# A change to a kernel

A Trainium2 kernel in raw Bass. Each change is traced through the code before it is run; then its result is given, and at the end why.

## The inputs

From the reference program:

~~~python
D_MODEL = 1024
BATCH = 1
SEQ = 256
DEPTH = 2
HEAD_DIM = 64
N_HEADS_A = 4
N_HEADS_B = 4
N_HEADS_C = 4
N_HEADS_D = 4
N_KV_D = 2
DIFF_DIM = HEAD_DIM // 2
IDX_HEADS = 8
IDX_DIM = 64
TOPK_MAX = 256
WINDOW = 128
BLOCK = 128
D_FF = 4 * D_MODEL
D_PLE = 256
ROPE_THETA = 10000.0
EPS = 1e-6
NEG_INF = -1e30
MIX_WIDTH = (N_HEADS_A + N_HEADS_B + N_HEADS_C + N_HEADS_D) * HEAD_DIM
SPLIT_WIDTHS = (
    N_HEADS_A * HEAD_DIM, N_HEADS_A * HEAD_DIM, N_HEADS_A * HEAD_DIM,
    IDX_HEADS * IDX_DIM, IDX_DIM, IDX_HEADS,
    N_HEADS_B * HEAD_DIM, N_HEADS_B * HEAD_DIM, N_HEADS_B * HEAD_DIM,
    N_HEADS_B,
    N_HEADS_C * HEAD_DIM, N_HEADS_C * HEAD_DIM, N_HEADS_C * HEAD_DIM,
    N_HEADS_D * HEAD_DIM, N_KV_D * HEAD_DIM, N_KV_D * HEAD_DIM,
)
D_IN = sum(SPLIT_WIDTHS)
ATTN_GROUPS = ((128, 1), (512, 4), (2048, 16))
N_GROUPS = len(ATTN_GROUPS)
HEADS_PER_GROUP = 6
N_ATTN_HEADS = N_GROUPS * HEADS_PER_GROUP
ATTN_WIDTH = N_ATTN_HEADS * HEAD_DIM
def setup_inputs(seed=0):
    out = dict(first_inputs(seed))
    for name, value in second_inputs(seed + 1).items():
        if name != "x":
            out[name + "_2"] = value
    return out
def setup_inputs(seed=0):
    import zlib
    import numpy as np
    out = dict(_drawn_inputs(seed))
    spreads = {}
    factors = {'lambda_q2': 5.467,
     'diff_subln': 2.851,
     'norm_pre_mlp': 2.765,
     'norm_post_mlp': 2.983,
     'rel_bias_2': 8.0,
     'b_in_2': 8.0,
     'sinks': 4.735}
    for name, (base, spread) in spreads.items():
        noise = np.random.default_rng([zlib.crc32(name.encode()), seed]).standard_normal(out[name].shape)
        drawn = base * np.exp(spread * noise) if base else spread * noise
        out[name] = __import__('jax').numpy.asarray(drawn.astype(out[name].dtype))
    for name, factor in factors.items():
        out[name] = (out[name] * factor).astype(out[name].dtype)
    return out
~~~

## The kernel

This version passes the check below. Parts that the changes do not touch are left out, as marked.

~~~python
import math
from contextlib import ExitStack
import numpy as np
import concourse.bass as bass
from concourse import mybir
F32 = mybir.dt.float32
F32R = mybir.dt.float32r
BF16 = mybir.dt.bfloat16
I32 = mybir.dt.int32
ALU = mybir.AluOpType
ACT = mybir.ActivationFunctionType
AX = mybir.AxisListType
P = 128
DM = 1024
S = 256
# ... lines 16 to 54 left out
T_QK, T_JOB, T_MIX, T_N2, T_P, T_MLP, T_PX, TS1 = 4, 11, 30, 34, 38, 40, 56, 60
T2_QK, T2_JOB, T2_RET, T2_YA, T2_YB, T2_M, T2_FX, T2_FFN, TS2 = 4, 13, 31, 39, 42, 50, 54, 58, 80
JOBS1 = [("B", 0, 0), ("A", 0, 0), ("B", 1, 0), ("C", 0, 0), ("C", 1, 0), ("C", 0, 1), ("C", 1, 1),
         ("A", 1, 0), ("D", 0, 0), ("D", 1, 0)]
Q_TURN_C, Q_TURN_D = 1, 5
# ... lines 60 to 63 left out
def job_banks(jobs, q):
    if jobs is JOBS2:
        return sum(2 * (m + 1) for _, m, _ in jobs[:q])
    between = 2 * (q >= Q_TURN_C) + 2 * (q >= Q_TURN_D)
    return sum(m + 1 for _, m, _ in jobs[:q]) + between
def job_end(jobs, q):
    return job_banks(jobs, q) + (2 if jobs is JOBS2 else 1) * (jobs[q][1] + 1)
# ... lines 71 to 90 left out
    def __init__(self, sem, per, credit=0, step=1):
        self.sem, self.per, self.credit, self.step = sem, per, credit, step
    def at(self, blk, layer, k):
        base = self.credit + (DEPTH * self.per[0] if blk else 0)
        return layer * (self.per[blk] * self.step) + (k + base) * self.step
# ... lines 96 to 130 left out
def program(nc, a, out):
    bias_rows = nc.dram_tensor("bias_rows", (18, P, 512), F32, kind="Internal").ap()
    with ExitStack() as ctx:
# ... lines 134 to 174 left out
        PR = room(12952, 2, 4, S)
        PT = room(15000, 2, TILES, 512)
# ... lines 177 to 237 left out
        T = psum("T", [P, 2, 512])
        A = psum("A", [P, 2, 512])
# ... lines 240 to 246 left out
        s_t = Tally(sem("s_t"), (TS1, TS2))
        s_thi = Tally(sem("s_thi"), (TS1 - 26, TS2 - 35))
        s_tfree = Tally(sem("s_tfree"), (TS1, TS2), credit=2)
# ... lines 250 to 266 left out
        s_log = Tally(sem("s_log"), (len(JOBS1), len(JOBS2)))
        s_nm = Tally(sem("s_nm"), (len(JOBS1), len(JOBS2)))
        s_exp = Tally(sem("s_exp"), (len(JOBS1), len(JOBS2)), credit=2)
        s_pv = Tally(sem("s_pv"), (len(JOBS1), len(JOBS2)))
        s_o = Tally(sem("s_o"), (len(JOBS1), len(JOBS2)), credit=2)
# ... lines 272 to 329 left out
        def _(sp):
            def slot_free(blk, L, u):
                if u >= RAW:
                    sp.wait_ge(*part_done(blk, L, 0, u - RAW, s_lo, s_lo1))
                elif L:
                    sp.wait_ge(*part_done(blk, L - 1, 0, u - RAW + (UNITS2 if blk else UNITS1), s_lo, s_lo1))
                elif blk:
# ... lines 337 to 454 left out
        def landed(blk, L, i, c):
            o, slot = i + c // RAW, c % RAW
            k = o + 1
            if blk and c >= V_FFN:
                if slot < 2:
                    k = o + 2
                elif c >= UNITS2 - 2:
# ... lines 462 to 479 left out
        def heads_out(q):
            return T[:, (T2_JOB + job_end(JOBS2, q)) % 2, 0:P]
# ... lines 482 to 498 left out
        def _(pe):
# ... lines 500 to 542 left out
            def transposes(blk, L, i, t, blocks):
                pe.wait_ge(s_tfree.sem, s_tfree.at(blk, L, 2 * i + t - 1))
                for n, src in enumerate(blocks):
                    tr = nc.tensor.transpose(T[:, t % 2, n * P:(n + 1) * P], src, ident[:])
                tr.then_inc(s_t.sem, 1)
# ... lines 548 to 555 left out
            def first_chunk(blk, L, c, t, x, group=0):
                for m in range(TILES):
                    for k in range(2):
                        pe.wait_ge(s_tfree.sem, s_tfree.at(blk, L, t + 2 * m + k + 1))
# ... lines 560 to 568 left out
            def job_outputs(blk, L, q, jobs, t0):
                kind, m, x = jobs[q]
                pe.wait_ge(s_tfree.sem, s_tfree.at(blk, L, t0 + job_end(jobs, q)))
                if jobs is JOBS1 and q == 0:
                    pe.wait_ge(s_evac.sem, s_evac.at(0, L, CH1))
                pe.wait_ge(s_o.sem, s_o.at(blk, L, q - 1))
                if kind == "E":
                    for h in range(2):
                        for g in range(3):
                            for kt in range(m + 1):
                                mm = nc.tensor.matmul(heads_out(q)[:, h * HD:(h + 1) * HD],
                                                      PT2[m][:, h, kt, g * P:(g + 1) * P],
                                                      ZV[:, kt, (g * HG + 2 * x + h) * HD:][:, 0:HD],
                                                      start=g == 0 and kt == 0, stop=g == 2 and kt == m)
                    mm.then_inc(s_pv.sem, 1)
                    return
                for u in range(4):
                    for kt in range(m + 1):
                        col = {"A": A_V + u * HD, "B": B_V + u * HD, "D": D_V + u // 2 * HD,
                               "C": C_V + (2 * (u // 2) + x) * HD}[kind]
                        mm = nc.tensor.matmul(A[:, q % 2, u * HD:(u + 1) * HD], PT[:, q % 2, kt, u * P:(u + 1) * P],
                                              Z[:, kt, col:col + HD], start=kt == 0, stop=kt == m)
                mm.then_inc(s_pv.sem, 1)
            def job_turn(blk, L, q, jobs, t0, probs):
                kind, m, _ = jobs[q]
                pe.wait_ge(s_exp.sem, s_exp.at(blk, L, q + 1))
                for kt in range(m + 1):
                    t = t0 + job_banks(jobs, q) + kt
                    transposes(blk, L, 0, t, [probs[:, q % 2, u, kt * P:(kt + 1) * P] for u in range(4)])
            def pair_turn(L, q, kt):
# ... lines 599 to 601 left out
                for h in range(2):
                    t = T2_JOB + job_banks(JOBS2, q) + 2 * kt + h
                    transposes(1, L, 0, t, [PR2[m][:, h, g, kt * P:(kt + 1) * P] for g in range(3)])
            pe.sem_inc(s_used.sem, s_used.credit)
            def logits1(L, q):
                kind, m, x = JOBS1[q]
                n = (m + 1) * P
                rows = slice(m * P, (m + 1) * P)
                if kind == "A":
                    pe.wait_ge(s_am.sem, s_am.at(0, L, m + 1))
                if kind in "CD":
                    q0 = Q_TURN_C if kind == "C" else Q_TURN_D
                    pe.wait_ge(s_tfree.sem, s_tfree.at(0, L, T_JOB + job_banks(JOBS1, q0)))
                if kind == "B":
# ... lines 616 to 618 left out
                for u in range(4):
                    if kind == "C":
                        qb, kb = 13 + u // 2, 15 + u // 2
                        part = slice(32 * (2 * x + u % 2), 32 * (2 * x + u % 2) + 32)
                    else:
                        qb, kb = {"A": (5 + u // 2, 7 + u // 2), "B": (9 + u // 2, 11 + u // 2),
                                  "D": (17 + u // 2, 19 + u // 2)}[kind]
# ... lines 626 to 631 left out
                for u in range(4):
                    if kind == "A":
                        mm = onto(u, 0, n, identb[:], amask[:, m, 0:n], True)
                        continue
                    if kind == "B":
                        for kt in range(m + 1):
                            onto(u, kt * P, n, LF[:, 4, kt, u:u + 1].to_broadcast([P, P]), tri[:, kt, kt * P:n], False)
                    if kind == "D" and m == 1:
# ... lines 640 to 642 left out
            def logits2(L, q):
                _, m, j = JOBS2[q]
# ... lines 645 to 653 left out
            def run_jobs(blk, L, jobs, t0, logits, probs, beside=None):
                for q in range(len(jobs) + 2):
                    if beside:
                        beside(q, False)
                    if q < len(jobs):
                        logits(L, q)
                    if beside:
                        beside(q, True)
                    if 1 <= q <= len(jobs):
                        job_turn(blk, L, q - 1, jobs, t0, probs)
                    if q >= 2:
                        job_outputs(blk, L, q - 2, jobs, t0)
# ... lines 666 to 671 left out
            for L in range(DEPTH):
# ... lines 673 to 696 left out
                pe.wait_ge(s_tfree.sem, s_tfree.at(0, L, T_QK + 3))
# ... lines 698 to 709 left out
                pe.wait_ge(s_tfree.sem, s_tfree.at(0, L, T_JOB))
                pe.wait_ge(s_evac.sem, s_evac.at(0, L, 5))
                pe.wait_ge(s_rl.sem, s_rl.at(0, L, 3))
                def beside(q, logits_made):
                    if not logits_made:
                        if q == Q_TURN_D + 1:
                            pe.wait_ge(s_prope.sem, s_prope.at(0, L, 4))
                            pe.wait_ge(s_tfree.sem, s_tfree.at(0, L, T_JOB + job_end(JOBS1, Q_TURN_D - 1)))
                            turn_qk(T_JOB - T_QK + job_banks(JOBS1, Q_TURN_D) - 2, zb(D_Q), zb(D_Q + P), db(P), db(2 * P))
                    elif q == 0:
                        w_in_unit(6, 0, LAST1)
                        pe.wait_ge(s_evac.sem, s_evac.at(0, L, 6))
                    elif q == Q_TURN_C + 1:
                        pe.wait_ge(s_prope.sem, s_prope.at(0, L, 2))
                        pe.wait_ge(s_tfree.sem, s_tfree.at(0, L, T_JOB + job_end(JOBS1, Q_TURN_C - 1)))
                        turn_qk(T_JOB - T_QK + job_banks(JOBS1, Q_TURN_C) - 2, zb(C_Q), zb(C_Q + P), zb(C_K), zb(C_K + P))
                        w_in_unit(6, 1, LAST1)
                        pe.wait_ge(s_tfree.sem, s_tfree.at(0, L, T_JOB + job_banks(JOBS1, Q_TURN_C)))
                    elif q == Q_TURN_D + 1:
                        pe.wait_ge(s_tfree.sem, s_tfree.at(0, L, T_JOB + job_banks(JOBS1, Q_TURN_D)))
                run_jobs(0, L, JOBS1, T_JOB, logits1, PR, beside)
                pe.wait_ge(s_o.sem, s_o.at(0, L, len(JOBS1)))
                turn(0, L, 0, T_MIX, Z[:, :, MIX0:MIX0 + DM], UK)
                pe.wait_ge(s_tfree.sem, s_tfree.at(0, L, T_MIX + 2))
# ... lines 734 to 737 left out
                pe.wait_ge(s_tfree.sem, s_tfree.at(0, L, T_N2))
# ... lines 739 to 742 left out
                def down(i, c, first, t):
                    pe.wait_ge(s_tfree.sem, s_tfree.at(0, L, 2 * i + t))
# ... lines 745 to 757 left out
                pe.wait_ge(s_tfree.sem, s_tfree.at(0, L, T_MLP + 16))
# ... lines 759 to 767 left out
            for L in range(DEPTH):
# ... lines 769 to 787 left out
                def ret_unit(u):
                    if u == 0:
                        pe.wait_ge(s_tfree.sem, s_tfree.at(1, L, T2_JOB))
                    elif u % 2 == 0:
# ... lines 792 to 795 left out
                for q in range(len(JOBS2) + 2):
# ... lines 797 to 800 left out
                    if 1 <= q <= len(JOBS2):
                        for kt in range(JOBS2[q - 1][1] + 1):
                            pair_turn(L, q - 1, kt)
                    if q + 1 < ATT_UNITS:
                        ret_unit(q + 1)
                def scores(h):
                    for kt in range(TILES):
                        for b in range(2):
                            o = A[:, h % 2, 0:S] if kt == 0 else A[:, h % 2, S:S + P]
                            mm = nc.tensor.matmul(o, QTR[:, 8 + 2 * h + b, kt * P:(kt + 1) * P],
                                                  QTR[:, 2 * h + b, kt * P:S], start=b == 0, stop=b == 1)
                    mm.then_inc(s_sc.sem, 1)
                def outputs(h):
                    v = lambda kt: VR[:, kt, h * RDV:(h + 1) * RDV]
# ... lines 815 to 823 left out
                pe.wait_ge(s_tfree.sem, s_tfree.at(1, L, T2_RET + 4))
# ... lines 825 to 829 left out
                pe.wait_ge(s_tfree.sem, s_tfree.at(1, L, T2_YA))
# ... lines 831 to 857 left out
                pe.wait_ge(s_tfree.sem, s_tfree.at(1, L, T2_M))
# ... lines 859 to 866 left out
                pe.wait_ge(s_tfree.sem, s_tfree.at(1, L, T2_M + 2))
# ... lines 868 to 871 left out
                pe.wait_ge(s_tfree.sem, s_tfree.at(1, L, T2_FX))
# ... lines 873 to 876 left out
                def down2(i, c, first, t):
                    pe.wait_ge(s_tfree.sem, s_tfree.at(1, L, 2 * i + t))
# ... lines 879 to 881 left out
                second_chunk(1, L, V_FFN + 2, lambda: inner_turn2(0, 0))
                down2(0, V_FFN + 4, True, T2_FFN + 2)
                inner_turn2(0, 1)
                with pe.Fori(0, FJ - 2) as i:
                    chunk(1, L, i, V_FFN + 6, 0)
                    down2(i, V_FFN + 8, False, T2_FFN + 4)
                    inner_turn2(i, 2)
                pe.wait_ge(s_tfree.sem, s_tfree.at(1, L, T2_FFN + 2 * FJ))
                last_columns(1, L, V_FFN + 42, MH, ML, 0, 2, (1, 2), lambda: turn_ahead(1, L, TS2, 2))
        @block.scalar
        def _(act):
            def act_(out_, in_, func, **kw):
                return nc.scalar.activation(out_, in_, func, **kw)
            def hi(blk, L, i, c):
                n, slot = size(blk, c), c % RAW
                act.wait_ge(s_raw[slot].sem, landed(blk, L, i, c))
                if (blk, L) != (0, 0) or c >= 2 * PARTS:
                    act.wait_ge(s_used.sem, s_used.at(blk, L, 4 * i + before(blk, L, c) + 1))
                act_(weights(blk, c, n)[0], raw[:, slot, 0:n], ACT.Copy).then_inc(part_sem(blk, c, s_hi, s_hi1), 1)
            def his(blk, L, i, *cs):
                for c in cs:
                    hi(blk, L, i, c)
            def turn_hi(blk, L, i, t, n, dst, per=2, gain=None):
                for b in range(0, n, per):
                    tt = t + b // per
                    act.wait_ge(s_t.sem, s_t.at(blk, L, 2 * i + tt + 1))
                    k = min(per, n - b)
                    src = T[:, tt % 2, 0:k * S].rearrange("p (k s) -> p k s", s=S)
                    if gain is None:
                        ins = act_(dst[:, b:b + k, :], src, ACT.Copy)
                    else:
                        for kk in range(k):
                            ins = act_(dst[:, b + kk, :], src[:, kk, :], ACT.Copy, scale=gain[:, b + kk:b + kk + 1])
                    ins.then_inc(s_thi.sem, 1)
            def row_hi(blk, L, t, m, gain=None):
                for b in range(2):
                    tt = t + 2 * m + b
                    act.wait_ge(s_t.sem, s_t.at(blk, L, tt + 1))
                    src = T[:, tt % 2, :].rearrange("p (k s) -> p k s", s=P)
                    dst = XH[:, UK * b:UK * b + UK, m * P:(m + 1) * P]
                    if gain is None:
                        ins = act_(dst, src, ACT.Copy)
                    else:
                        for k in range(UK):
                            ins = act_(dst[:, k, :], src[:, k, :], ACT.Copy, scale=gain[:, UK * b + k:UK * b + k + 1])
                    ins.then_inc(s_thi.sem, 1)
            def turn_copy(blk, L, t, n, dst):
                for b in range(0, n, 2):
                    tt = t + b // 2
                    act.wait_ge(s_t.sem, s_t.at(blk, L, tt + 1))
                    k = min(2, n - b)
                    act_(dst[:, b:b + k, :], T[:, tt % 2, 0:k * S].rearrange("p (k s) -> p k s", s=S),
                         ACT.Copy).then_inc(s_tfree.sem, 1)
            def root(blk, L, k, norm, n, m=0):
                act.wait_ge(s_ms.sem, s_ms.at(blk, L, k))
                act_(stat[:, 1, norm, m:m + n], stat[:, 0, norm, m:m + n], ACT.Sqrt).then_inc(s_sd.sem, 1)
            def exps(blk, L, q, jobs, probs):
                kind, m, _ = jobs[q]
                n = (m + 1) * P
                act.wait_ge(s_nm.sem, s_nm.at(blk, L, q + 1))
                if kind == "D":
                    act_(es[:, q, :], ds_[:, q, :], ACT.Exp)
                for u in range(4):
# ... lines 945 to 950 stand in the diff
                for h in range(2):
                    ins = act_(PR2[m][:, h], PR2[m][:, h], ACT.Exp, bias=nm[:, q, h:h + 1], scale=SCALE["E"],
                               accum_out=ls[:, q, h:h + 1])
                ins.then_inc(s_exp.sem, 1)
            def pair_copies(L, q):
                m = JOBS2[q][1]
                for kt in range(m + 1):
                    for h in range(2):
                        t = T2_JOB + job_banks(JOBS2, q) + 2 * kt + h
                        act.wait_ge(s_t.sem, s_t.at(1, L, t + 1))
                        act_(PT2[m][:, h, kt], T[:, t % 2, 0:384], ACT.Copy).then_inc(s_tfree.sem, 1)
            act.sem_inc(s_exp.sem, s_exp.credit)
            act.wait_ge(s_pre, 1)
            row_hi(0, 0, 0, 0, pre[:, 0, 0])
            hi(0, 0, 0, 0)
            act.wait_ge(s_ang, 1)
            act_(cosd[:], sind[:], ACT.Sin, scale=0.5)
            act.drain()
            act_(sind[:], sind[:], ACT.Sin).then_inc(s_sin, 1)
            hi(0, 0, 0, 1)
            row_hi(0, 0, 0, 1, pre[:, 0, 0])
            for L in range(DEPTH):
                act.wait_ge(s_x.sem, s_x.at(0, L, 0))
                for m in range(TILES):
                    ins = act_(room(10240, TILES, DM)[:, m], X[:, m, :], ACT.Square, accum_out=stat[:, 0, 0, m:m + 1])
                ins.then_inc(s_ss.sem, 1)
                root(0, L, 1, 0, 2)
                def project(i, c, cols=COLS):
                    act.wait_ge(s_used.sem, s_used.at(0, L, 4 * i + 2 * c + 2))
                    for m in range(TILES):
                        dst = Z[:, m, c * COLS:c * COLS + cols] if isinstance(i, int) else \
                            Z[:, m, bass.ds(i * 1024 + c * COLS, cols)]
                        src = pair(2 if c == CH1 - 1 else c % 2)[:, m, 0:cols]
                        ins = act_(dst, src, ACT.Copy, scale=stat[:, 2, 0, m:m + 1])
                    ins.then_inc(s_evac.sem, 1)
                act.wait_ge(s_rs.sem, s_rs.at(0, L, 1))
                for c in range(3):
                    his(0, L, 0, 2 * c + 2, 2 * c + 3)
                    project(0, c)
                    if (L, c) == (0, 1):
                        act.wait_ge(s_tab, 1)
                        act_(lsum, lsum, ACT.Exp).then_inc(s_le, 1)
                def relus(n_dot, m, heads):
                    n, nj = (m + 1) * P, len(heads) // 2
                    act.wait_ge(s_dot.sem, s_dot.at(0, L, n_dot))
                    act.wait_ge(s_rlf.sem, s_rlf.at(0, L, m))
                    dst = RL[:, heads[0]:heads[0] + len(heads), 0:n].rearrange("p (j b) s -> p b j s", b=2)
                    act_(dst, A[:, :, 0:nj * n].rearrange("p b (j s) -> p b j s", s=n), ACT.Relu).then_inc(s_rl.sem, 1)
                hi(0, L, 0, 8)
                turn_copy(0, L, T_QK, 5, QT)
                hi(0, L, 0, 9)
                project(0, 3)
                hi(0, L, 0, 10)
                relus(1, 0, range(IDX_HEADS))
                hi(0, L, 0, 11)
                project(0, 4)
                relus(2, 1, range(4))
                act.wait_ge(s_lf.sem, s_lf.at(0, L, 1))
                act_(LF[:, 1], LF[:, 1], ACT.Exp).then_inc(s_lg.sem, 1)
                turn_copy(0, L, T_QK + 3, 4, QT[:, 5:9])
                hi(0, L, 0, 12)
                act.wait_ge(s_lf.sem, s_lf.at(0, L, 2))
                act_(LF[:, 2], LF[:, 2], ACT.Ln).then_inc(s_lg.sem, 1)
                relus(3, 1, range(4, 8))
# ... lines 1015 to 1022 stand in the diff
                    elif q == Q_TURN_D:
                        turn_copy(0, L, T_JOB + job_banks(JOBS1, Q_TURN_D) - 2, 4, QT[:, 17:21])
                    elif q in (0, 3):
                        hi(0, L, 0, U_OUT + (q == 3))
                turn_hi(0, L, 0, T_MIX, UK, XH)
                root(0, L, 2, 1, 8)
                hi(0, L, 0, U_OUT + 2)
                turn_hi(0, L, 0, T_MIX + 2, UK, XH[:, UK:KB])
                hi(0, L, 0, U_MLP)
                def square(k, m, n, bank):
                    act_(room(8192, 2, TILES, COLS)[:, n, m], pair(bank)[:, m, :], ACT.Square,
                         accum_out=stat[:, 0, k, 2 * n + m:2 * n + m + 1]).then_inc(s_sq.sem, 1)
                his(0, L, 0, U_OUT + 3, U_MLP + 1)
                act.wait_ge(s_half.sem, s_half.at(0, L, 1))
                square(2, 0, 0, 1)
                square(2, 0, 1, 0)
                root(0, L, 3, 2, 1, 0)
                row_hi(0, L, T_N2, 0, pre[:, 1, L])
                act.wait_ge(s_used.sem, s_used.at(0, L, U_OUT + 4))
                square(2, 1, 0, 1)
                square(2, 1, 1, 0)
                root(0, L, 4, 2, 1, 1)
                row_hi(0, L, T_N2, 1, pre[:, 1, L])
                act.wait_ge(s_x.sem, s_x.at(0, L, 1))
                for m in range(TILES):
                    ins = act_(room(10240, TILES, DM)[:, m], X[:, m, :], ACT.Square, accum_out=stat[:, 0, 3, m:m + 1])
                ins.then_inc(s_ss.sem, 1)
                root(0, L, 5, 3, 2)
                act.wait_ge(s_rs.sem, s_rs.at(0, L, 2))
                def inner(i, j, used, bank=0):
                    act.wait_ge(s_used.sem, s_used.at(0, L, 4 * i + used))
                    for m in range(TILES):
                        ins = act_(H[:, m, :], pair(bank)[:, m, :], ACT.Relu, scale=stat[:, 2, 3, m:m + 1])
                    ins.then_inc(s_act.sem, 1)
                hi(0, L, 0, U_MLP + 2)
                inner(0, 0, U_MLP + 2, 2)
                turn_hi(0, L, 0, T_P, 2, YH, per=1)
                hi(0, L, 0, U_MLP + 3)
                turn_hi(0, L, 0, T_MLP, UK, MH)
                with act.Fori(0, 6) as i:
                    his(0, L, i, U_MLP + 4, U_MLP + 5)
                    inner(i, 1, U_MLP + 4)
                    his(0, L, i, U_MLP + 6, U_MLP + 7)
                    turn_hi(0, L, i, T_MLP + 2, UK, MH)
                his(0, L, 0, U_MLP + 28, U_MLP + 29)
                inner(0, 7, U_MLP + 28)
                hi(0, L, 0, U_PLE0)
                turn_hi(0, L, 0, T_MLP + 14, UK, MH)
                his(0, L, 0, U_DN7, U_DN7 + 1)
                act.wait_ge(s_used.sem, s_used.at(0, L, U_PLE0 + 1))
                act_(PP[:, :, 0:COLS], pair(0), ACT.Copy).then_inc(s_pp.sem, 1)
                hi(0, L, 0, U_PLE1 + 1)
                act.wait_ge(s_half.sem, s_half.at(0, L, 2))
                square(4, 0, 0, 1)
                square(4, 0, 1, 2)
                root(0, L, 6, 4, 1, 0)
                hi(0, L, 0, U_PLE1)
                row_hi(0, L, T_PX, 0)
                act.wait_ge(s_used.sem, s_used.at(0, L, U_DN7 + 2))
                square(4, 1, 0, 1)
                hi(0, L, 0, U_PLE1 + 2)
                square(4, 1, 1, 2)
                root(0, L, 7, 4, 1, 1)
                act.wait_ge(s_used.sem, s_used.at(0, L, U_PLE1 + 1))
                act_(PP[:, :, COLS:DM], pair(0), ACT.Copy).then_inc(s_pp.sem, 1)
                row_hi(0, L, T_PX, 1)
                his(0, L, 0, U_PLE1 + 3, U_PLE1 + 4)
                def sigmoid(n, m):
                    act_(SG[:, m], pair(1 - n)[:, m], ACT.Sigmoid).then_inc(s_sg.sem, 1)
# ... lines 1092 to 1104 left out
            for L in range(DEPTH):
# ... lines 1106 to 1129 left out
                def gate(c, func, dst, src):
                    act.wait_ge(s_evac.sem, s_evac.at(1, L, c + 1))
                    act_(dst, src, func).then_inc(s_sz.sem, 1)
# ... lines 1133 to 1157 left out
                def inner2(i, j, used, bank=0):
                    act.wait_ge(s_used.sem, s_used.at(1, L, 4 * i + used))
                    act_(H2, pair(bank)[:, :, 0:256], ACT.Silu).then_inc(s_act.sem, 1)
# ... lines 1161 to 1183 left out
        def _(pool):
# ... lines 1185 to 1264 left out
            for L in range(DEPTH):
# ... lines 1266 to 1270 left out
                bias_tiles(0, (s_t.sem, s_t.at(1, L, T2_QK)))
                bias_tiles(1, (s_t.sem, s_t.at(1, L, T2_QK)))
                bias_tiles(2, (s_nm.sem, s_nm.at(1, L, 2)))
        @block.vector
        def _(dve):
# ... lines 1276 to 1284 left out
            def turn_lo(blk, L, i, t, n, hx, lx, per=2, gain=None):
                for b in range(0, n, per):
# ... lines 1287 to 1289 left out
                    src = T[:, tt_ % 2, 0:k * S].rearrange("p (k s) -> p k s", s=S)
                    if gain is None:
                        ins = tt(lx[:, b:b + k, :], src, hx[:, b:b + k, :].bitcast(F32), ALU.subtract)
                    else:
                        for kk in range(k):
                            ins = stt(out=lx[:, b + kk, :], in0=src[:, kk, :], scalar=gain[:, b + kk:b + kk + 1],
                                      in1=hx[:, b + kk, :].bitcast(F32), op0=ALU.mult, op1=ALU.subtract)
                    ins.then_inc(s_tfree.sem, 1)
            def row_lo(blk, L, t, m, b, gain=None):
                tt_ = t + 2 * m + b
                dve.wait_ge(s_thi.sem, s_thi.at(blk, L, split_no(blk, tt_) + 1))
                src = T[:, tt_ % 2, :].rearrange("p (k s) -> p k s", s=P)
                hx, lx = (x[:, UK * b:UK * b + UK, m * P:(m + 1) * P] for x in (XH, XL))
                if gain is None:
                    ins = tt(lx, src, hx.bitcast(F32), ALU.subtract)
                else:
                    for k in range(UK):
                        ins = stt(out=lx[:, k, :], in0=src[:, k, :], scalar=gain[:, UK * b + k:UK * b + k + 1],
                                  in1=hx[:, k, :].bitcast(F32), op0=ALU.mult, op1=ALU.subtract)
                ins.then_inc(s_tfree.sem, 1)
            def row_los(blk, L, t, m, gain=None):
                for b in range(2):
                    row_lo(blk, L, t, m, b, gain)
            def mean(norm, n, width):
                return ts(stat[:, 0, norm, 0:n], stat[:, 0, norm, 0:n], 1.0 / width, EPS, ALU.mult, ALU.add)
            def row_mean(norm, m):
                st = stat[:, 0, norm, m:m + 1]
                tt(st, st, stat[:, 0, norm, 2 + m:3 + m], ALU.add)
                dve.drain()
                ts(st, st, 1.0 / DM, EPS, ALU.mult, ALU.add).then_inc(s_ms.sem, 1)
            def invert(blk, L, k, norm, n, m=0):
                dve.wait_ge(s_sd.sem, s_sd.at(blk, L, k))
                return nc.vector.reciprocal(stat[:, 2, norm, m:m + n], stat[:, 1, norm, m:m + n])
            def prep(blk, L, q, jobs):
                kind, m, _ = jobs[q]
                n = (m + 1) * P
                dve.wait_ge(s_log.sem, s_log.at(blk, L, q + 1))
                g = G[:, 2 * (q % 2):2 * (q % 2) + 2, :].rearrange("p b (h s) -> p h b s", s=S)
                nc.vector.tensor_reduce(mx[:, q, :].rearrange("p (h b) -> p h b", b=2), g[:, :, :, 0:n], AX.X, ALU.max)
                dve.drain()
                if kind == "D":
                    tt(mx[:, q, :], mx[:, q, :], sink8[:, 4 * L:4 * L + 4], ALU.max)
                    dve.drain()
                ins = ts(nm[:, q, :], mx[:, q, :], -SCALE[kind], None, ALU.mult)
                if kind == "D":
                    dve.drain()
                    ins = tt(ds_[:, q, :], sink[:, 4 * L:4 * L + 4], nm[:, q, :], ALU.add)
                ins.then_inc(s_nm.sem, 1)
            def pair_prep(L, q):
                _, m, j = JOBS2[q]
                if m == 0:
                    dve.wait_ge(s_br[j % 2].sem, s_br[j % 2].at(1, L, j // 2 + 1))
                dve.wait_ge(s_log.sem, s_log.at(1, L, q + 1))
                dve.sem_inc(s_seen, 1)
                for h in range(2):
                    bias = BR[j % 2][:, 3 * h:3 * h + 3, P * (1 - m):S].bitcast(F32)
                    nc.vector.tensor_tensor_reduce(PR2[m][:, h], logit_set(q, h), bias, 1.0, 2 * NEG, ALU.add, ALU.max,
                                                   mx[:, q, h:h + 1])
                dve.drain()
                ts(nm[:, q, 0:2], mx[:, q, 0:2], -SCALE["E"], None, ALU.mult).then_inc(s_nm.sem, 1)
            def pair_outputs(L, q):
                _, m, j = JOBS2[q]
                dve.wait_ge(s_pv.sem, s_pv.at(1, L, q + 1))
                nc.vector.reciprocal(rl[:, q, 0:2], ls[:, q, 0:2])
                dve.drain()
# ... lines 1355 to 1367 stand in the diff
                if kind == "D":
                    tt(ls[:, q, :], ls[:, q, :], es[:, q, :], ALU.add)
                    dve.drain()
                nc.vector.reciprocal(rl[:, q, :], ls[:, q, :])
                dve.drain()
                src = A[:, q % 2, 0:4 * HD].rearrange("p (u d) -> p u d", d=HD)
                by = rl[:, q, :].unsqueeze(2).to_broadcast([P, 4, HD])
                if kind != "C":
                    dst = Z[:, m, MIX0 + MIXCOL[kind]:MIX0 + MIXCOL[kind] + 4 * HD].rearrange("p (u d) -> p u d", d=HD)
                    tt(dst, src, by, ALU.mult).then_inc(s_o.sem, 1)
                    return
                odd = rl[:, q, :].rearrange("p (h m) -> p h m", m=2)[:, :, 1]
                ts(odd, odd, lam[:, L:L + 1], -1.0, ALU.mult, ALU.mult)
                dve.drain()
                both = CB.rearrange("p (u d) -> p u d", d=HD)
                tt(both, src, by, ALU.mult)
# ... lines 1384 to 1397 stand in the diff
                        beside(q)
            for t in (s_tfree, s_evac, s_rlf, s_o, s_sgf):
                dve.sem_inc(t.sem, t.credit)
            dve.wait_ge(s_xin, 32)
            dve.sem_inc(s_xh.sem, 2)
            dve.wait_ge(s_pret, 1)
            nc.vector.tensor_copy(pre[:].rearrange("p n l k -> p (n l k)"), A[:, 0, 0:2 * DEPTH * KB]).then_inc(s_pre, 1)
            def angles():
                dve.wait_ge(s_const, 32)
                nc.vector.tensor_copy(posf[:], posi[:])
                dve.drain()
                for m in range(TILES):
                    ts(sind[:, m, :], freq[:], posf[:, m:m + 1], None, ALU.mult)
                dve.drain()
                magic = 12582912.0
                ts(turns, sind[:], 1.0 / (2 * math.pi), magic, ALU.mult, ALU.add)
                dve.drain()
                ts(turns, turns, magic, None, ALU.subtract)
                c1 = 6.28125
                c2 = float(np.float32(round((2 * math.pi - c1) * 2 ** 21) / 2 ** 21))
                for c in (c1, c2, 2 * math.pi - c1 - c2):
                    dve.drain()
                    stt(out=sind[:], in0=turns, scalar=-c, in1=sind[:], op0=ALU.mult, op1=ALU.add)
                dve.drain()
                ts(sind[:], sind[:], 3.1415925, -3.1415925, ALU.min, ALU.max).then_inc(s_ang, 1)
            angles()
            dve.wait_ge(s_xin1, 16)
            dve.sem_inc(s_x.sem, 2)
            nc.vector.tensor_copy(identb[:], ident[:])
            dve.drain()
            def bias_vectors():
                dve.wait_ge(s_bmm, 1)
                tt(rowsb, A[0:18, 1, :], ok[:, 0], ALU.mult)
                dve.drain()
                tt(rowsb, rowsb, ok[:, 1], ALU.add).then_inc(s_bvec, 1)
                dve.wait_ge(s_const2, 64)
                nc.vector.tensor_copy(maskb[:], masks)
            def times_gain(L, norm, row, m, n, bank):
                cols = slice(n * COLS, (n + 1) * COLS)
                dve.wait_ge(s_sq.sem, s_sq.at(0, L, 2 * (norm - 2) + 2 * m + n + 1))
                tt(NG[:, m, cols], pair(bank)[:, m, :], gains[:, row, cols], ALU.mult).then_inc(s_ng.sem, 1)
            def add_normed(norm, m):
                dve.drain()
                for c in range(2):
                    xc = X[:, m, c * COLS:(c + 1) * COLS]
                    ins = stt(out=xc, in0=NG[:, m, c * COLS:(c + 1) * COLS], scalar=stat[:, 2, norm, m:m + 1],
                              in1=xc, op0=ALU.mult, op1=ALU.add)
                    ins.then_inc((s_xh, s_x)[m].sem, 1)
            row_los(0, 0, 0, 0, pre[:, 0, 0])
            los(0, 0, 0, 0, 1)
            row_los(0, 0, 0, 1, pre[:, 0, 0])
            for L in range(DEPTH):
                dve.wait_ge(s_ss.sem, s_ss.at(0, L, 1))
                mean(0, 2, DM).then_inc(s_ms.sem, 1)
                invert(0, L, 1, 0, 2).then_inc(s_rs.sem, 1)
                los(0, L, 0, 2, 3)
                los(0, L, 0, 4, 5)
                if L == 0:
                    bias_vectors()
                los(0, L, 0, 6, 7)
                dve.wait_ge(s_evac.sem, s_evac.at(0, L, 3))
                dve.wait_ge(s_rot0, 1)
                dve.wait_ge(s_const3, 48)
# ... lines 1461 to 1464 left out
                    ins = nc.vector.tensor_copy(DUP[:, :, r * HD:(r + 1) * HD], Z[:, :, A_IK:A_IK + HD])
                ins.then_inc(s_rope.sem, 1)
                los(0, L, 0, 8, 9, 10)
                def scores(m):
                    n = (m + 1) * P
                    sc = SCO[:, 0:n]
                    dve.drain()
                    dve.wait_ge(s_rl.sem, s_rl.at(0, L, 1 + 2 * m))
                    ts(sc, RL[:, 0, 0:n], IW[:, m, 0:1], None, ALU.mult)
                    for h in range(1, IDX_HEADS):
                        dve.drain()
                        ins = stt(out=sc, in0=RL[:, h, 0:n], scalar=IW[:, m, h:h + 1], in1=sc, op0=ALU.mult, op1=ALU.add)
                    ins.then_inc(s_rlf.sem, 1)
                    dve.drain()
                    tt(sc, sc, causal[:, m, 0:n], ALU.add)
                def pick(m, keys):
                    sc = SCO[:, 0:(m + 1) * P]
                    for _ in range(keys // 8):
                        dve.drain()
                        nc.vector.max(m8[:], sc)
                        dve.drain()
                        nc.vector.match_replace(out=sc, in_to_replace=m8[:], in_values=sc, imm_value=TAKEN)
                def mask(m):
                    n = (m + 1) * P
                    sc = SCO[:, 0:n]
                    dve.drain()
                    ts(sc, sc, TAKEN / 2, NEG, ALU.is_gt, ALU.mult)
                    dve.drain()
                    tt(amask[:, m, 0:n], sc, causal[:, m, 0:n], ALU.min).then_inc(s_am.sem, 1)
                def gates(step):
                    if step == 0:
                        dve.wait_ge(s_cur, 1)
                        dve.wait_ge(s_evac.sem, s_evac.at(0, L, 5))
                        tt(LF[:, 0], Z[:, :, B_F:B_F + 4], bforget[:, 4 * L:4 * L + 4].unsqueeze(1).to_broadcast([P, TILES, 4]), ALU.add)
                        dve.drain()
                        stt(out=LF[:, 1], in0=LF[:, 0], scalar=-1.0, in1=LF[:, 0], op0=ALU.mult,
                            op1=ALU.min).then_inc(s_lf.sem, 1)
                        ts(LF[:, 3], LF[:, 0], 0.0, None, ALU.min)
                        return
                    dve.wait_ge(s_lg.sem, s_lg.at(0, L, step))
                    if step == 1:
                        ts(LF[:, 2], LF[:, 1], 1.0, None, ALU.add).then_inc(s_lf.sem, 1)
                        return
                    tt(LF[:, 3], LF[:, 3], LF[:, 2], ALU.subtract)
                    dve.drain()
                    ts(LF[:, 4], LF[:, 3], -1.0 / SCALE["B"], None, ALU.mult).then_inc(s_lf.sem, 1)
                scores(0)
                pick(0, TOPK // 2)
                gates(0)
                pick(0, TOPK // 4)
                gates(1)
                lo(0, L, 0, 11)
                pick(0, TOPK // 4)
                mask(0)
                gates(2)
                lo(0, L, 0, 12)
                scores(1)
                def beside(q):
                    if q == 0:
                        lo(0, L, 0, 13)
                    if q in (0, 1, 4, 5):
                        pick(1, TOPK // 4)
                    if q == 5:
# ... lines 1528 to 1534 stand in the diff
                dve.drain()
                nc.vector.tensor_reduce(stat[:, 0, 1, :], CS.rearrange("p m h d -> p (m h) d"), AX.X, ALU.add)
                dve.drain()
                mean(1, 8, HD).then_inc(s_ms.sem, 1)
                invert(0, L, 2, 1, 8)
                dve.drain()
                co = CO.rearrange("p m h d -> p (m h) d")
                tt(co, co, stat[:, 2, 1, :].unsqueeze(2).to_broadcast([P, 8, HD]), ALU.mult)
                dve.drain()
                c0 = MIX0 + MIXCOL["C"]
                for m in range(TILES):
                    ins = tt(Z[:, m, c0:c0 + 256].rearrange("p (h d) -> p h d", d=HD), CO[:, m],
                             subln[:, L * HD:(L + 1) * HD].unsqueeze(1).to_broadcast([P, 4, HD]), ALU.mult)
                ins.then_inc(s_mix.sem, 1)
                lo(0, L, 0, U_OUT + 2)
                turn_lo(0, L, 0, T_MIX + 2, UK, XH[:, UK:KB], XL[:, UK:KB])
                los(0, L, 0, U_MLP, U_OUT + 3, U_MLP + 1)
                dve.wait_ge(s_gain.sem, s_gain.at(0, L, 2))
                times_gain(L, 2, 0, 0, 0, 1)
                times_gain(L, 2, 0, 0, 1, 0)
                row_mean(2, 0)
                invert(0, L, 3, 2, 1, 0)
                add_normed(2, 0)
                row_los(0, L, T_N2, 0, pre[:, 1, L])
                times_gain(L, 2, 0, 1, 0, 1)
                times_gain(L, 2, 0, 1, 1, 0)
                row_mean(2, 1)
                invert(0, L, 4, 2, 1, 1)
                add_normed(2, 1)
                row_los(0, L, T_N2, 1, pre[:, 1, L])
                dve.wait_ge(s_ss.sem, s_ss.at(0, L, 2))
                mean(3, 2, DM).then_inc(s_ms.sem, 1)
                invert(0, L, 5, 3, 2).then_inc(s_rs.sem, 1)
                dve.drain()
                def inner(i, j, bank=0):
                    dve.wait_ge(s_act.sem, s_act.at(0, L, i + j + 1))
                    for m in range(TILES):
                        ins = stt(out=H[:, m, :], in0=pair(bank)[:, m, :], scalar=stat[:, 2, 3, m:m + 1], in1=H[:, m, :],
                                  op0=ALU.mult, op1=ALU.mult)
                    ins.then_inc(s_h.sem, 1)
                lo(0, L, 0, U_MLP + 2)
                inner(0, 0, 2)
                turn_lo(0, L, 0, T_P, 2, YH, YL, per=1)
                lo(0, L, 0, U_MLP + 3)
                turn_lo(0, L, 0, T_MLP, UK, MH, ML)
                with dve.Fori(0, 6) as i:
                    los(0, L, i, U_MLP + 4, U_MLP + 5)
                    inner(i, 1)
                    los(0, L, i, U_MLP + 6, U_MLP + 7)
                    turn_lo(0, L, i, T_MLP + 2, UK, MH, ML)
                los(0, L, 0, U_MLP + 28, U_MLP + 29)
                inner(0, 7)
                lo(0, L, 0, U_PLE0)
                turn_lo(0, L, 0, T_MLP + 14, UK, MH, ML)
                los(0, L, 0, U_DN7, U_DN7 + 1, U_PLE1 + 1)
                times_gain(L, 4, 1, 0, 0, 1)
                times_gain(L, 4, 1, 0, 1, 2)
                row_mean(4, 0)
                invert(0, L, 6, 4, 1, 0)
                add_normed(4, 0)
                lo(0, L, 0, U_PLE1)
                row_los(0, L, T_PX, 0)
                times_gain(L, 4, 1, 1, 0, 1)
# ... lines 1598 to 1620 left out
            for L in range(DEPTH):
# ... lines 1622 to 1676 left out
                for c in range(11, 15):
                    if c in (12, 13):
                        los(1, L, 0, 2 * c + 2, 2 * c + 3)
                    elif c == 14:
# ... lines 1681 to 1822 left out
def kernel(**inputs):
# ... lines 1824 to 1827 left out
    a = {k[3:]: nc.dram_tensor(k, v.shape, mybir.dt.from_np(v.dtype), kind="ExternalInput").ap()
         for k, v in arrays.items()}
    out = nc.dram_tensor("out", (1, S, DM), F32, kind="ExternalOutput").ap()
    program(nc, a, out)
    return run_bass_kernel_spmd(nc, [arrays], core_ids=[0]).results[0]["out"]
~~~

## The check

Each version is built for the chip and then run in the instruction-level simulator with its race detector on. The run must end, and the outputs must be finite and agree with the reference within bounds. A version can fail by a data race, a semaphore race, a deadlock, NaN or inf, wrong values, a read of memory that it has not written, or a refusal by the build. The simulator fills memory that was never written with NaN and refuses most reads of bytes that still belong to an earlier tile.

## Change 1, to the kernel above

~~~diff
--- before.py
+++ after.py
@@ -945,6 +945,11 @@
                     ins = act_(probs[:, q % 2, u, 0:n], logit(q, u)[:, 0:n], ACT.Exp, bias=nm[:, q, u:u + 1],
                                scale=SCALE[kind], accum_out=ls[:, q, u:u + 1])
                 ins.then_inc(s_exp.sem, 1)
+            def job_copies(L, q):
+                for kt in range(JOBS1[q][1] + 1):
+                    t = T_JOB + job_banks(JOBS1, q) + kt
+                    act.wait_ge(s_t.sem, s_t.at(0, L, t + 1))
+                    act_(PT[:, q % 2, kt], T[:, t % 2, :], ACT.Copy).then_inc(s_tfree.sem, 1)
             def pair_exps(L, q):
                 m = JOBS2[q][1]
                 act.wait_ge(s_nm.sem, s_nm.at(1, L, q + 1))
@@ -1015,8 +1020,11 @@
                 turn_copy(0, L, T_QK + 5, 4, QT[:, 9:13])
                 hi(0, L, 0, 13)
                 project(0, 5)
-                for q in range(len(JOBS1)):
-                    exps(0, L, q, JOBS1, PR)
+                for q in range(len(JOBS1) + 1):
+                    if q:
+                        job_copies(L, q - 1)
+                    if q < len(JOBS1):
+                        exps(0, L, q, JOBS1, PR)
                     if q == Q_TURN_C + 1:
                         turn_copy(0, L, T_JOB + job_banks(JOBS1, Q_TURN_C) - 2, 4, QT[:, 13:17])
                         project(0, 6, LAST1)
@@ -1355,13 +1363,6 @@
                 tt(YA[:, m, 2 * j * HD:2 * (j + 1) * HD].rearrange("p (h d) -> p h d", h=2),
                    heads_out(q).rearrange("p (h d) -> p h d", h=2),
                    rl[:, q, 0:2].unsqueeze(2).to_broadcast([P, 2, HD]), ALU.mult).then_inc(s_o.sem, 1)
-            def copy_turned(blk, L, q, jobs, t0, dst):
-                kind, m, _ = jobs[q]
-                w = 4 * P
-                for kt in range(m + 1):
-                    t = t0 + job_banks(jobs, q) + kt
-                    dve.wait_ge(s_t.sem, s_t.at(blk, L, t + 1))
-                    nc.vector.tensor_copy(dst[:, q % 2, kt, 0:w], T[:, t % 2, 0:w]).then_inc(s_tfree.sem, 1)
             def outputs(blk, L, q, jobs):
                 kind, m, x = jobs[q]
                 dve.wait_ge(s_pv.sem, s_pv.at(blk, L, q + 1))
@@ -1384,14 +1385,12 @@
                 dve.drain()
                 two = CB.rearrange("p (h m d) -> p h m d", m=2, d=HD)
                 tt(CO[:, m, :, :].rearrange("p (h x) d -> p h x d", x=2)[:, :, x, :], two[:, :, 0, :], two[:, :, 1, :], ALU.add).then_inc(s_o.sem, 1)
-            def run_jobs(blk, L, jobs, t0, dst, beside=None):
+            def run_jobs(blk, L, jobs, beside=None):
                 for q in range(len(jobs) + 2):
                     if q < len(jobs):
                         prep(blk, L, q, jobs)
                     if q == Q_TURN_C + 1:
                         lo(blk, L, 0, U_OUT)
-                    if 1 <= q <= len(jobs):
-                        copy_turned(blk, L, q - 1, jobs, t0, dst)
                     if q >= 2:
                         outputs(blk, L, q - 2, jobs)
                     if beside:
@@ -1528,7 +1527,7 @@
                         mask(1)
                     elif q == 9:
                         lo(0, L, 0, U_OUT + 1)
-                run_jobs(0, L, JOBS1, T_JOB, PT, beside)
+                run_jobs(0, L, JOBS1, beside)
                 turn_lo(0, L, 0, T_MIX, UK, XH, XL)
                 dve.drain()
                 tt(CS, CO, CO, ALU.mult)
~~~

### Trace

1. Hunks in order.
   - ACT gains `job_copies`: it reads PSUM `T[:, t % 2, :]`, writes SBUF `PT[:, q % 2, kt]`, waits on `s_t` and increments `s_tfree`.
   - The ACT job loop becomes `range(len(JOBS1) + 1)`, with `job_copies(L, q - 1)` ahead of `exps(q)`.
   - DVE loses `copy_turned`, with its wait on `s_t` and its increment of `s_tfree`.
   - DVE `run_jobs` loses `t0, dst` and the call, and the call site is adapted.

2. Operands of the new copy. `T` is `[P, 2, 512]`, so `T[:, t % 2, :]` is 512 columns. `PT` is `room(15000, 2, TILES, 512)`, so `PT[:, q % 2, kt]` is also 512. The removed form used `w = 4 * P = 512`, so the extents are equal. ScalarE may read PSUM and write SBUF, as `turn_copy` does with the same function `ACT.Copy`. Names `T_JOB`, `PT` and `JOBS1` exist. These operands are legal.

3. Bank numbers of the jobs, from `job_banks` with `between = 2 * (q >= 1) + 2 * (q >= 5)`. The m+1 values are 1,1,2,1,2,1,2,2,1,2.
   - Job 0: 0 banks before it, t = 11.
   - Job 1: 1 + 2 = 3, t = 14. The gap, t = 12 and 13, belongs to the C turn.
   - Job 2: 4, t = 15, 16. Job 3: 6, t = 17. Job 4: 7, t = 18, 19.
   - Job 5: 7 + 4 = 11, t = 22. The gap, t = 20 and 21, belongs to the D turn.
   - Job 9 ends at 19, so t = 30, which is `T_MIX`.

   So `T_MIX` still agrees with the count of releases, since each copied bank still gives one increment.

4. Does the moved increment keep `s_tfree` ordered? In the job stretch the releases are now all ACT's: `job_copies` and the two `turn_copy` calls. DVE resumes with `turn_lo(0, L, 0, T_MIX, ...)`. ACT's `turn_hi` at `T_MIX` stands after the loop, and the printed `row_lo` shows the `s_thi` wait of this kind; `turn_lo`'s wait is left out. ACT is a strict FIFO engine in the Trainium skill's account of the engine queues, so releases follow ACT's program order. That order now has to match PE's order of filling the banks, which is the next question.

5. PE's order at its first trips of `run_jobs`: `beside(q, False)`, `logits(q)`, `beside(q, True)`, `job_turn(q - 1)`, `job_outputs(q - 2)`.
   - q = 0: logits 0, then `w_in_unit(6, 0, LAST1)`.
   - q = 1: logits 1, then `job_turn(0)`, which transposes t = 11 and raises `s_t` to 12 (layer 0).
   - q = 2: logits 2. Then `beside(2, True)` takes the branch `q == Q_TURN_C + 1`. It waits for `s_tfree.at(0, L, T_JOB + job_end(JOBS1, 0))`, that is 12 releases plus credit 2 = 14. It calls `turn_qk(11 - 4 + 3 - 2 = 8, ...)`, which by its offset from `T_QK` is t = 12, 13; its body is left out. It runs `w_in_unit(6, 1, LAST1)`, and then waits `s_tfree.at(0, L, T_JOB + job_banks(JOBS1, Q_TURN_C))`, that is at(14) = 16. Only after that comes `job_turn(1)`, which transposes t = 14.

6. ACT's order at the same trips.
   - q = 0: `exps(0)`, then `hi(0, L, 0, U_OUT)`.
   - q = 1: `job_copies(L, 0)` waits `s_t >= 12` for t = 11 and releases it, giving `s_tfree` = 2 + 12 = 14. Then `exps(1)`.
   - q = 2: `job_copies(L, 1)` comes first. Its t is 11 + 3 = 14, so it waits `s_t >= 15`. Then `exps(2)`. Only then, under `if q == Q_TURN_C + 1:`, does `turn_copy(0, L, T_JOB + job_banks(JOBS1, Q_TURN_C) - 2, 4, QT[:, 13:17])` copy t = 12, 13.

7. Can `s_t` reach 15 while ACT stands there? The fifteenth transposition group is t = 14, from `job_turn(1)`. On PE's in-order stream it stands behind the wait for `s_tfree >= 16`. `s_tfree` is 14 after job 0. The two missing increments are those of t = 12 and 13, and the line that makes them is the `turn_copy` in ACT's q = 2 trip, behind the blocked `job_copies(L, 1)`. So ACT waits for PE's t = 14, and PE waits for ACT's t = 12, 13.

8. Could another engine supply the two increments? DVE's `run_jobs` now has `prep`, `lo(blk, L, 0, U_OUT)`, `outputs` and `beside`. `prep` and `outputs` increment `s_nm` and `s_o`, and neither touches `s_tfree`. `beside` calls `lo`, `pick` and `mask`, and `mask` increments `s_am`. DVE's next release is `turn_lo` at `T_MIX`, after all jobs. DVE itself stops in `outputs(0)` at q = 2, since `job_outputs(0)` on PE follows the blocked wait. Even without the explicit wait for at(14), `transposes` for t = 14 waits at(13) = 15, which needs the release of t = 12, so the cycle does not rest on one line.

   Before the change this order worked because DVE did the copy of job 1 while ACT went straight from `exps(2)` to `turn_copy`.

9. Is the D turn placed the same way? ACT calls its `turn_copy` under `elif q == Q_TURN_D:`, at q = 5, after `job_copies(4)` (t = 18, 19) and before `job_copies(5)` (t = 22) at q = 6. PE turns D at q = 6 before `job_turn(5)`. ACT's order there is 18, 19, 20, 21, 22, so that one is consistent. Only the C turn sits one trip too late.

10. Does `PT` reuse hold? `job_copies(q)` writes `PT[:, q % 2]`, last read by `job_outputs(q - 2)`. For q = 2, the ACT trip is q = 3, after `s_t` for t = 15, issued by PE's q = 3 `job_turn(2)`, which comes after `job_outputs(0)` in PE's q = 2 trip. TensorE matmuls complete in program order, so the `s_t` wait covers it. `job_outputs` waits `s_tfree.at(t0 + job_end)` before it reads `PT`, which covers the copy. No race here.

11. Weighing. The cycle of steps 5 to 8 lies in layer 0, trip q = 2, and is fixed by program order on both engines, so it is met on every schedule. Nothing found earlier gives a race, a bad operand or a wrong value. The forecast is a hang, with ACT waiting on `s_t >= 15` and PE on `s_tfree >= 16`.

Verdict before the run: it deadlocks (chance of passing: 3 in 100).

### Result

The version deadlocked.

~~~text
DeadlockException: Deadlock detected!
simulate(): machine quiescent with 20 timeline(s) still parked — deadlock:
  core 0 I-10309: parked on SemWait { wait: SyncWait { sync_type: semaphore, id: 110, ant_name: Some("s_evac"), wait_mode: sem_ge_imm, wait_value: Some(9), wait_reg: None }, receive_overhead_ns: 35 }
  core 0 I-10621: parked on SemWait { wait: SyncWait { sync_type: semaphore, id: 134, ant_name: Some("s_pv"), wait_mode: sem_ge_imm, wait_value: Some(1), wait_reg: None }, receive_overhead_ns: 7 }
  core 0 I-1386: parked on SemWait { wait: SyncWait { sync_type: semaphore, id: 113, ant_name: Some("s_tfree"), wait_mode: sem_ge_imm, wait_value: Some(16), wait_reg: None }, receive_overhead_ns: 12 }
  core 0 I-8662: parked on SemWait { wait: SyncWait { sync_type: semaphore, id: 111, ant_name: Some("s_t"), wait_mode: sem_ge_imm, wait_value: Some(15), wait_reg: None }, receive_overhead_ns: 8 }
[cut]
~~~

## Trying a fix

Steps 5 to 8 found this fault: the parked waits for `s_t` 15 and `s_tfree` 16 are its two sides, ACT in `job_copies(L, 1)` and PE before `job_turn(1)`. Only the C turn's `turn_copy` has to move ahead; step 9 clears the D turn.

~~~diff
--- before.py
+++ after.py
@@ -1022,4 +1022,6 @@
                 project(0, 5)
                 for q in range(len(JOBS1) + 1):
+                    if q == Q_TURN_C + 1:
+                        turn_copy(0, L, T_JOB + job_banks(JOBS1, Q_TURN_C) - 2, 4, QT[:, 13:17])
                     if q:
                         job_copies(L, q - 1)
@@ -1027,5 +1029,4 @@
                         exps(0, L, q, JOBS1, PR)
                     if q == Q_TURN_C + 1:
-                        turn_copy(0, L, T_JOB + job_banks(JOBS1, Q_TURN_C) - 2, 4, QT[:, 13:17])
                         project(0, 6, LAST1)
                     elif q == Q_TURN_D:
~~~

ACT now releases t = 11, 12, 13, 14 in PE's order, so `s_tfree` reaches 16 before `job_copies(L, 1)` needs t = 14. `project(0, 6, LAST1)` stays behind `exps(2)`; `job_outputs(0)`, which likely needs it, follows `job_turn(1)`, so no new cycle appears. Release counts stay equal. The remaining risk is an unprinted Pool wait before the C turn, or a memory overlap of `PT` or `QT` in a left-out line; both look unlikely. Chance of passing: 88 in 100.

The patched version passed the check.

The run confirms that the reordered `turn_copy` ends the deadlock and that the whole change then passes; the patched version was not run on a chip. The patch cures the fault and keeps the change whole. It gives up one freedom: `exps(2)` now stands behind the C turn's copies. The forecast's remarks on `job_outputs(0)`, Pool and overlaps of `PT` or `QT` rest partly on left-out lines; this run met no such fault.

## Why change 1 failed

The deciding rule comes from the code: two in-order streams, each waiting for a step that stands behind the other's wait, cannot end. Before the change, job 1's copy stood in DVE's stream and could not hold back ACT's `turn_copy`. A chip would hang too: the Trainium skill's PSUM page gives ScalarE a strict FIFO queue and has TensorE start its matmuls in program order, and its page on hangs lists unsatisfiable semaphore waits. Not run on a chip.

The trace in hindsight. The forecast of a hang was right, and steps 5 to 8 decided it; step 8 also foresaw that DVE would stop in `outputs(0)`. Step 5 took t = 12, 13 for `turn_qk` from its offset, the body being left out; the printed `turn_copy` of the C turn reads the same two. Step 4 left `turn_lo`'s wait open, and the stop came too early to settle it. Steps 9 and 10, the D turn and the reuse of `PT`, were not reached in the failing run; the patched version keeps the order of step 9 and passed with both.

To carry over. When copies that free shared buffers move to another in-order engine, list the fills in the producer's order and check that no copy on the new engine waits for a fill that needs a release standing behind that copy, the engine's existing copies from the same buffers included. With two alternating banks and one count of releases, as here, the copies must follow the order of the fills.
